# A change to a kernel

A Trainium2 kernel in raw Bass. Each change is traced through the code before it is run; then its result is given, and at the end why.

## The inputs

From the reference program:

~~~python
D_MODEL = 1024
BATCH = 1
SEQ = 256
DEPTH = 2
GRID_W = 64
CTX_LEN = 256
D_MIX = D_MODEL
HEAD_DIM = 64
ATT_W = D_MIX // 2
N_HEADS = ATT_W // HEAD_DIM
N_KV_HEADS = 2
GQA_GROUP = N_HEADS // N_KV_HEADS
KV_W = N_KV_HEADS * HEAD_DIM
CONV_W = D_MIX // 4
FOUR_W = D_MIX - ATT_W - CONV_W
FOUR_HEADS = 4
FOUR_HEAD_DIM = FOUR_W // FOUR_HEADS
CONV_K = 31
WINDOW = 128
BLOCK = 128
ROPE_BASE = 10000.0
EPS = 1e-6
NEG_INF = -1e30
SPLITS = (ATT_W, KV_W, KV_W, ATT_W, CONV_W, CONV_W, CONV_W, FOUR_W, FOUR_W)
IN_W = ATT_W + 2 * KV_W + ATT_W + 3 * CONV_W + 2 * FOUR_W
DEPTH_2 = 1
ROPE_THETA = 10000.0
RMS_EPS = 1e-6
Q_BLOCK = 128
A_HEADS = 8
A_KV_HEADS = 2
IDX_HEADS = 4
IDX_DIM = 64
TOPK_MAX = 256
B_PATTERNS = ((128, 1), (512, 4), (2048, 16))
B_N_GROUPS = 3
B_HEADS = 8
MEM_LEN = 256
M_HEADS = 4
M_HEAD_DIM = 128
BRANCH_WIDTH = 512
N_BRANCHES = 3
MOE_GROUPS = 4
EXPERTS_PER_GROUP = 4
N_EXPERTS = 16
MOE_TOPK = 2
EXPERT_HIDDEN = 512
IN_WIDTH = 6212
def setup_inputs(seed=0):
    out = dict(first_inputs(seed))
    for name, value in second_inputs(seed + 1).items():
        if name != "x":
            out[name + "_2"] = value
    return out
def setup_inputs(seed=0):
    import zlib
    import numpy as np
    out = dict(_drawn_inputs(seed))
    spreads = {}
    factors = {'attn_sink': 8.0,
     'conv_b': 3.333,
     'conv_ln_g': 4.75,
     'conv_ln_b': 3.989,
     'b_four': 4.503,
     'g_mem_2': 8.0,
     'b_gate_2': 2.725,
     'b_group_2': 29.84,
     'b_sub_2': 43.792,
     'g_final_2': 7.774,
     'g_ffn_2': 6.942}
    for name, (base, spread) in spreads.items():
        noise = np.random.default_rng([zlib.crc32(name.encode()), seed]).standard_normal(out[name].shape)
        drawn = base * np.exp(spread * noise) if base else spread * noise
        out[name] = jnp.asarray(drawn.astype(out[name].dtype))
    for name, factor in factors.items():
        out[name] = (out[name] * factor).astype(out[name].dtype)
    return out
~~~

## The kernel

This version passes the check below. Parts that the changes do not touch are left out, as marked.

~~~python
from contextlib import ExitStack
import numpy as np
import concourse.bass as bass
from concourse import mybir
ALU = mybir.AluOpType
ACT = mybir.ActivationFunctionType
AX = mybir.AxisListType
F32 = mybir.dt.float32
P = 128
D = 1024
KT = D // P
SEQ = 256
TT = SEQ // P
# ... lines 14 to 22 left out
IN1 = 20
AQ, AK, AV, IQ, IK, BQ, BK, BV, MQ = 0, 4, 5, 6, 8, 9, 21, 33, 45
IN2 = 49
MK, MV = IN2, IN2 + 4
# ... lines 27 to 32 stand in the diff
SLOTS = 6
BASE = PADDED // UNIT
PAIR_UNITS = 12
PAIRS = N_EXP // 2
# ... lines 37 to 70 left out
def constants():
    f = np.float32
    c0, c1, c2 = np.zeros((P, N_C0), f), np.zeros((P, N_C1), f), np.zeros((P, N_C2), f)
# ... lines 74 to 114 left out
def build(nc, w_stream, x_in, mem_in, cols_in, wfour_in, wsmall_in, c0_in, c1_in, c2_in, out):
    ctx = ExitStack()
    with ctx:
        def sb(name, shape):
            return ctx.enter_context(nc.sbuf_tensor(name, shape, F32))
        def sem(name):
            return ctx.enter_context(nc.semaphore(name))
        ring = sb("ring", [P, SLOTS, UNIT, KT * P])
        X = sb("X", [P, 2, KT, SEQ])
        H = sb("H", [P, 2, KT, SEQ])
        PR = sb("PR", [P, 2 * IN1, SEQ])
        UN = sb("UN", [P, 4352])
        Y = sb("Y", [P, 16, SEQ])
        RS = sb("RS", [P, 512])
        RI = sb("RI", [P, 512])
        MOD = sb("MOD", [P, DEPTH, ADA, 2])
        GS = sb("GS", [P, KT, 2])
        SC = sb("SC", [P, KT, 2])
# ... lines 133 to 136 left out
        S = sb("S", [P, 2, 772])
# ... lines 138 to 140 left out
        c0 = sb("c0", [P, N_C0])
# ... lines 142 to 177 left out
        MK1 = E1[:, 6800:6832].rearrange("p (t n) -> p t n", t=TT)
        CN = E1[:, 6832:6840]
        lin = [ctx.enter_context(nc.psum_tensor(f"lin{i}", [P, 512], F32)) for i in range(2)]
        aux = [ctx.enter_context(nc.psum_tensor(f"aux{i}", [P, 512], F32)) for i in range(2)]
# ... lines 182 to 189 stand in the diff
        bias_ready, probs_ready, sink_in = (sem(n) for n in ("bias_ready", "probs_ready", "sink_in"))
        silu_c, sinks_ready, pads_ready = sem("silu_c"), sem("sinks_ready"), sem("pads_ready")
        sq_ready, sq_used = sem("sq_ready"), sem("sq_used")
        dve_step = sem("dve_step")
        roped, conv_done, conv_sq, conv_norm, conv_act = (
            sem(n) for n in ("roped", "conv_done", "conv_sq", "conv_norm", "conv_act"))
        idx_mask, merged, gains_ready = sem("idx_mask"), sem("merged"), sem("gains_ready")
        NORMS = ["l0", "l1", "fin1", "mix", "mem", "ffn", "fin2"]
        normed = {n: sem(f"normed_{n}") for n in NORMS}
        shifted = {n: sem(f"shifted_{n}") for n in ("l0", "l1")}
        route_a, route_b, places_from = sem("route_logits"), sem("route_exp"), sem("places_from")
        rows_turned = sem("rows_turned")
        (e_first, e_third, e_silu, e_hidden, e_turned, e_hid_in, e_gathered, e_te_in, e_y, e_y_lo, e_y_hi, e_sel, e_sw,
         e_swt, e_swt_in, e_out, e_added, pairs_in) = (sem(n) for n in (
             "e_first", "e_third", "e_silu", "e_hidden", "e_turned", "e_hid_in", "e_gathered", "e_te_in", "e_y", "e_y_lo",
             "e_y_hi", "e_sel", "e_sw", "e_swt", "e_swt_in", "e_out", "e_added", "pairs_in"))
        def col(name, i=0, n=1):
            a = COL[name][0] + i
            return cols[:, a:a + n]
# ... lines 209 to 257 left out
        turn = {}
# ... lines 259 to 262 left out
        def _(pe):
            mm, tr = nc.tensor.matmul, nc.tensor.transpose
            at = {"lin": 0, "aux": 0, "block": 0, "sq": 0, "owed": 0, "open": 0}
            def lin_bank(key=None):
                n = at["lin"]
                if n >= 2:
                    pe.wait_ge(lin_taken, n - 1)
                at["lin"] += 1
                if key is not None:
                    turn[key] = n
                return lin[n % 2]
            def aux_bank(key=None):
                n = at["aux"]
                if n >= 2:
                    pe.wait_ge(aux_taken, n - 1)
# ... lines 278 to 281 left out
            def frees(m):
                if at["owed"]:
                    at["owed"] -= 1
                    m.then_inc(unit_free, 1)
            def unit_of_weights():
                u = at["block"] // UNIT
                at["block"] += UNIT
                at["owed"], at["open"] = at["owed"] + at["open"], 0
                pe.wait_ge(unit_in[u % SLOTS], 16 * (u // SLOTS + 1))
                return ring[:, u % SLOTS, :, :].rearrange("p b (k n) -> p (b k) n", n=512)
# ... lines 292 to 299 left out
            def product(dst, rhs, wait_k=None):
                w = block_of_weights()
                for k in range(KT):
                    if wait_k:
                        wait_k(k)
                    m = mm(dst, w[:, k, :], rhs(k), start=k == 0, stop=k == KT - 1)
                    if k < KT - 1:
                        frees(m)
                return m
            def mean_square(name, ns):
                bank = lin_bank(name)
                for k in range(KT):
                    pe.wait_ge(sq_ready, at["sq"] * KT + k + 1)
# ... lines 313 to 334 stand in the diff
                for j in range(3):
                    if j:
                        pe.wait_ge(rows_turned, 2 * layer + j)
                    q = slice(32 * j, 32 * j + 2)
                    for r in range(2):
                        for c in range(4):
                            t = 12 * r + 4 * j + c
                            m = tr(bank[:, 2 * t:2 * t + 2], S[q, r, 1 + c * P:1 + (c + 1) * P], t0("ident")[q, 32 * j:32 * j + 2])
                    if j < 2:
                        m.then_inc(rows_turned, 1)
                m.then_inc(lin_ready, 1)
            def rotate(key, src, n_done):
                pe.wait_ge(lin_taken, n_done + 1)
                mm(aux_bank(("rot", key))[:, 0:SEQ], cb[:, 0:P], src, start=True, stop=True).then_inc(aux_ready, 1)
            def turn_tile(key, n_done, v, n):
                pe.wait_ge(lin_taken, n_done + 1)
                bank = aux_bank(("turn", key))
                for j in range(n):
                    m = tr(bank[:, j * P:(j + 1) * P], SQ[:, v % 2, j * P:(j + 1) * P], t0("ident"))
                m.then_inc(aux_ready, 1)
            def attention(name):
                items = STAGES[name]
                for i in range(len(items) + 2):
# ... lines 358 to 367 left out
                    if 1 <= i <= len(items):
# ... lines 369 to 371 left out
                        for j in range(nk):
# ... lines 373 to 375 left out
                            if j % 4 == 3 or j == nk - 1:
                                m.then_inc(lin_ready, 1)
                        T_LAST[g] = at["lin"] - 1
                    if i >= 2:
                        it, g = items[i - 2], first[name] + i - 2
                        pe.wait_ge(lin_taken, T_LAST[g] + 1)
# ... lines 382 to 384 left out
                        for j, v in enumerate(it["vs"]):
                            m = mm(bank[:, 0:v.shape[-1]], PT[:, g % 2, j * P:(j + 1) * P], v, start=j == 0, stop=j == nk - 1)
                        m.then_inc(aux_ready, 1)
            def outputs_turned(name, key, base, ns):
                pe.wait_ge(aux_taken, V_TURN[first[name] + len(STAGES[name]) - 1] + 1)
                for j in range(4):
                    bank = aux_bank((key, j))
# ... lines 392 to 401 stand in the diff
                if layer:
                    mean_square(L, 2)
                later, v = None, 0
                for t in range(IN1):
                    both = layer == 0 or t in (KK, VV)
                    n = 512 if both else 256
                    bank = lin_bank((L, t))
                    product(bank[:, 0:n], (lambda k: H[:, 0:2, k, :]) if both else (lambda k: H[:, 0, k, :]),
                            (lambda k: pe.wait_ge(shifted[L], 2 * k + 2)) if t == 0 else None).then_inc(lin_ready, 1)
                    if later:
                        later()
                        later = None
                    if t == KK or QQ <= t < FU:
                        later = lambda t=t: rotate((L, t), P1[:, t, 0, :], turn[L, t])
# ... lines 416 to 421 stand in the diff
                for t in range(2):
                    m = mm(bank[:, 0:n], t0("ones_c"), CV[:, t, 0:ns, :], start=t == 0, stop=t == 1)
                m.then_inc(aux_ready, 1)
                pe.wait_ge(aux_taken, turn["turn", (L, FU + 1)] + 1)
                for s in range(ns):
                    for f in range(2):
                        bank = aux_bank((L, "dft", s, f))
                        for t in range(TT):
                            m = mm(bank[:, :], FT[:, s * TT + t, f * P:(f + 1) * P], t1(f"dft{t}"), start=t == 0, stop=t == 1)
# ... lines 431 to 433 left out
                for t in range(2):
                    m = mm(bank[:, 0:n], t0("ones_c"), SQ[:, t, 0:n], start=t == 0, stop=t == 1)
                m.then_inc(lin_ready, 1)
                for f in range(2):
                    pe.wait_ge(aux_taken, turn[L, "dft", ns - 1, f] + 1)
                    bank = aux_bank((L, "mix", f))
                    mm(bank[:, 0:n], t1("bc"), CS[:, f, 0:ns, 0:256], start=True, stop=False)
                    mm(bank[:, 0:n], t1("bs"), CS[:, f, 0:ns, 256:512], start=False, stop=True).then_inc(aux_ready, 1)
                pe.wait_ge(aux_taken, turn[L, "mix", 1] + 1)
                for t in range(2):
                    bank = aux_bank((L, "four", t))
# ... lines 445 to 452 stand in the diff
                pe.wait_ge(aux_taken, turn[(L, "o"), 3] + 1)
# ... lines 454 to 472 stand in the diff
                    later = lambda t=t: rotate(("in2", t), PR[:, AT[t], :], turn["in2", t])
                    ropes += 1
                if t == BQ:
                    bank = aux_bank("iw")
                    for tt in range(TT):
                        for k in range(KT):
                            m = mm(bank[:, 4 * tt:4 * tt + 4], H[:, 0, k, tt * P:(tt + 1) * P], wsmall[:, k, 20:24],
                                   start=k == 0, stop=k == KT - 1)
                    m.then_inc(aux_ready, 1)
                if t == BQ + 2:
                    pe.wait_ge(roped, 5 * DEPTH + 8)
                    for tt in range(TT):
                        s, w = IDX_TURN + tt, P * (tt + 1)
                        pe.wait_ge(scores_taken, s - 1)
                        for h in range(4):
                            r = slice(h % 2 * HD, h % 2 * HD + HD)
                            a = h % 2 * 512 + h // 2 * w
# ... lines 490 to 508 stand in the diff
            attention("b")
            outputs_turned("b", "ob", 2, 1)
            attention("m")
            outputs_turned("m", "om", 0, 1)
            for mp in range(4):
                for t in (2 * mp, 2 * mp + 1):
                    for b in range(3):
                        bank = lin_bank(("gate", t, b))
                        product(bank[:, 0:SEQ], lambda k: H[:, 0, k, :]).then_inc(lin_ready, 1)
                if mp == 0:
                    pe.wait_ge(aux_taken, turn["om", 3] + 1)
# ... lines 520 to 534 left out
            for tt in range(TT):
                for k in range(KT):
                    pe.wait_ge(normed["ffn"], k + 1)
# ... lines 538 to 540 left out
            for tt in range(TT):
                for half in range(2):
# ... lines 543 to 545 left out
                    m.then_inc(lin_ready, 1)
# ... lines 547 to 553 left out
            mm(bank[:, 32:48], one, MK1[:, 1, :], start=False, stop=True).then_inc(aux_ready, 1)
# ... lines 555 to 562 left out
            def scatter(i):
                pe.wait_ge(e_y_lo, i + 1)
                pe.wait_ge(e_y_hi, i + 1)
                pe.wait_ge(e_swt_in, i + 1)
                for q in range(4):
                    if q >= 2:
                        pe.wait_ge(e_added, 4 * i + q - 1)
                    for b in range(2):
                        a = 2 * q + b
                        m = mm(sc[:, 1, q % 2 * 512 + b * SEQ:q % 2 * 512 + (b + 1) * SEQ], YS[:, a * P:(a + 1) * P], SWT,
                               start=True, stop=True)
                    m.then_inc(e_out, 1)
            pe.wait_ge(aux_taken, at["aux"])
            pe.wait_ge(lin_taken, at["lin"])
# ... lines 577 to 582 left out
            with pe.Fori(0, n_pairs) as i:
# ... lines 584 to 587 left out
                def both(bank, left, n_k, j0, done):
                    for half in range(n_k // 4):
                        w = [unit(j0 + 2 * half + x) for x in range(2)]
                        for k in range(4):
                            for x in range(2):
                                c = slice(x * CAP, (x + 1) * CAP)
                                last = 4 * half + k == n_k - 1
                                m = mm(bank[c, :], left[:, 4 * half + k, c], w[x][:, k, :], start=half + k == 0, stop=last)
                                if not (last and x == 1):
                                    frees(m)
                        at["owed"] += 2
                    m.then_inc(done, 1)
# ... lines 600 to 607 stand in the diff
                for k in range(4):
                    m = tr(aux[0][:, k * P:(k + 1) * P], HS[:, k * P:(k + 1) * P], t0("ident"))
                m.then_inc(e_turned, 1)
                pe.wait_ge(e_hid_in, i + 1)
# ... lines 612 to 625 left out
            for k in range(KT):
                pe.wait_ge(sq_ready, at["sq"] * KT + k + 1)
                m = mm(bank[:, 0:SEQ], t0("ones_d"), SQ[:, k % 2, 0:SEQ], start=k == 0, stop=k == KT - 1)
                m.then_inc(lin_ready if k == KT - 1 else sq_used, 1)
        @block.sync
        def _(sp):
            def load(u, slot):
                src = w_stream[u] if isinstance(u, int) else w_stream[bass.ds(u, 1)].rearrange("u p b n -> (u p) b n")
                sp.dma_start(ring[:, slot, :, :], src).then_inc(unit_in[slot], 16)
# ... lines 635 to 651 left out
            sp.wait_ge(normed["fin2"], KT)
            sp.dma_start(out, H[:, 0, :, :]).then_inc(out_s, 16)
            sp.wait_ge(out_s, 16)
        @block.scalar
        def _(act):
            fn = nc.scalar.activation
            at = {"lin": 0, "sq": 0}
            def take():
                n = at["lin"]
# ... lines 661 to 675 stand in the diff
                sinks = sum(x["sink"] is not None for n_, its in STAGES.items() for x in its if first[n_] < first[name])
                for i in range(len(items) + 1):
                    if i < len(items):
                        it, g = items[i], first[name] + i
# ... lines 680 to 685 left out
                        p = S[:, g % 2, lo:1 + it["w"]]
                        fn(p, p, ACT.Exp, bias=ST[:, g % 4, 1:2], scale=it["scale"],
                           accum_out=ST[:, g % 4, 2:3]).then_inc(probs_ready, 1)
                    if i >= 1:
                        it, g = items[i - 1], first[name] + i - 1
                        if g >= 2:
                            act.wait_ge(aux_ready, V_TURN[g - 2] + 1)
                        for a in range(0, it["w"], 512):
                            b = min(a + 512, it["w"])
# ... lines 695 to 727 stand in the diff
                    bank = take()[:, 0:n * SEQ]
                    if t == VV or FU <= t < GA:
                        if v >= 2:
                            act.wait_ge(aux_ready, turn["turn", (L, FU + v - 3 if v > 2 else VV)] + 1)
                        fn(SQ[:, v % 2, 0:n * SEQ], bank, ACT.Copy).then_inc(lin_taken, 1)
                        v += 1
# ... lines 734 to 756 stand in the diff
                        act.wait_ge(aux_ready, turn["turn", ("in2", turned[v - 2])] + 1)
                    fn(SQ[:, v % 2, 0:SEQ], bank, ACT.Copy).then_inc(lin_taken, 1)
                    v += 1
                else:
                    fn(PR[:, AT[t], :], bank, ACT.Copy).then_inc(lin_taken, 1)
            for name in "abm":
                attention(name)
            for t in range(KT):
                for b in range(3):
                    fn(PR[:, 3 * t + b, :], take()[:, 0:SEQ], ACT.Sigmoid, bias=col("b_gate", b * KT + t)).then_inc(lin_taken, 1)
            squares("ffn", lambda k: X[:, 0, k, :], 1, lambda k: act.wait_ge(aux_taken, turn["out2", k] + 1))
            for tt in range(TT):
                for half in range(2):
                    fn(TK[:, tt, 512 * half:512 * half + 512], take()[:, :], ACT.Copy).then_inc(lin_taken, 1)
            act.wait_ge(route_a, 1)
            for tt in range(TT):
                r = RO[:, tt, :]
                fn(r[:, 44:48], r[:, 0:4], ACT.Exp, bias=r[:, 24:25], accum_out=r[:, 25:26])
                fn(r[:, 26:27], r[:, 27:28], ACT.Exp, bias=r[:, 28:29]).then_inc(route_b, 1)
            act.wait_ge(pairs_in, 1)
            n_pairs = act.value_load(NP[0:1, 0:1], min_val=PAIRS, max_val=PAIRS * PASSES)
            def gathered(n):
                for half in range(2):
                    act.wait_ge(e_gathered, 2 * n + half + 1)
                    fn(TE[:, 4 * half:4 * half + 4, :].rearrange("p k n -> p (k n)"), sc[:, 0, half * 512:(half + 1) * 512],
                       ACT.Copy).then_inc(e_te_in, 1)
            gathered(0)
            with act.Fori(0, n_pairs) as i:
                act.wait_ge(e_first, i + 1)
                fn(SG, lin[0][:, :], ACT.Silu).then_inc(e_silu, 1)
                gathered(i + 1)
                act.wait_ge(e_turned, i + 1)
                fn(HT.rearrange("p k n -> p (k n)"), aux[0][:, :], ACT.Copy).then_inc(e_hid_in, 1)
                act.wait_ge(e_y, 2 * i + 1)
                fn(YS[:, 0:512], aux[1][:, :], ACT.Copy).then_inc(e_y_lo, 1)
            act.wait_ge(e_added, 4 * n_pairs + 4)
            for k in range(KT):
                if k >= 2:
                    act.wait_ge(sq_used, (KT - 1) * at["sq"] + k - 1)
                fn(SQ[:, k % 2, 0:SEQ], X[:, 0, k, :], ACT.Square).then_inc(sq_ready, 1)
            act.wait_ge(lin_ready, at["lin"] + 1)
            fn(RS[:, 0:SEQ], lin[0][:, 0:SEQ], ACT.Sqrt, bias=col("eps")).then_inc(lin_taken, 1)
        @block.gpsimd
        def _(pool):
# ... lines 801 to 804 left out
            for name in ("l0", "l1"):
                for i, it in enumerate(STAGES[name]):
# ... lines 807 to 809 left out
                    nc.gpsimd.tensor_copy(S[:, g % 2, 0:1], SK[:, it["sink"]:it["sink"] + 1]).then_inc(sink_in, 1)
        @block.vector
        def _(dve):
            v = nc.vector
            at = {"aux": 0, "step": 0}
            def step(ins):
                at["step"] += 1
                ins.then_inc(dve_step, 1)
                return at["step"]
            def after(n):
                dve.wait_ge(dve_step, n)
            def take(key=None):
                n = at["aux"]
                assert key is None or turn[key] == n, (key, turn[key], n)
                at["aux"] += 1
                dve.wait_ge(aux_ready, n + 1)
                return aux[n % 2]
            def norm(name, src, dst, gain, ns):
                n = ns * SEQ
                dve.wait_ge(lin_taken, turn[name] + 1)
                after(step(v.reciprocal(RI[:, 0:n], RS[:, 0:n])))
                for k in range(KT):
                    for s in range(ns):
                        v.scalar_tensor_tensor(out=dst(k, s), in0=src(k, s), scalar=gain(k, s), in1=RI[:, s * SEQ:(s + 1) * SEQ],
                                               op0=ALU.mult, op1=ALU.mult).then_inc(normed[name], 1)
                dve.wait_ge(normed[name], ns * KT)
            def modulation(layer):
                dve.wait_ge(lin_taken, turn["mod", layer] + 1)
                for s in range(2):
                    n = step(v.tensor_tensor(MOD[:, layer, :, s], MOD[:, layer, :, s], col(f"b_ada{layer}", 0, ADA), ALU.add))
                return n
# ... lines 841 to 855 left out
            def attention(name):
                items = STAGES[name]
                for i in range(len(items) + 2):
                    if i < len(items):
# ... lines 860 to 868 left out
                        v.tensor_scalar(st[:, 1:2], st[:, 0:1], -it["scale"], None, ALU.mult).then_inc(bias_ready, 1)
                    if i >= 2:
# ... lines 871 to 875 left out
                        v.tensor_scalar(it["o"], bank[:, 0:it["o"].shape[-1]], st[:, 3:4], None, ALU.mult).then_inc(aux_taken, 1)
            dve.wait_ge(cols_in_s, 16)
            v.tensor_scalar(SK[:, :], col("sink", 0, 16), float(HD) ** 0.5, None, ALU.mult).then_inc(sinks_ready, 1)
            n_mod = modulation(0)
            for layer in range(DEPTH):
                L = f"l{layer}"
# ... lines 882 to 884 left out
                if layer == 0:
                    dve.wait_ge(x_in_s, 16)
                norm(L, lambda k, s: X[:, s, k, :], lambda k, s: H[:, s, k, :], lambda k, s: GS[:, k, s:s + 1], 2)
                dve.wait_ge(lin_taken, turn[L, CA + 1] + 1)
# ... lines 889 to 893 left out
                def conv(n_taps):
                    for _ in range(min(n_taps, len(taps))):
# ... lines 896 to 900 left out
                        else:
                            ins = v.scalar_tensor_tensor(out=CV[:, t, 0:ns, :], in0=u, scalar=w, in1=CV[:, t, 0:ns, :],
# ... lines 903 to 907 left out
                for t in [KK, VV, QQ, QQ + 1, QQ + 2, QQ + 3, FU, FU + 1]:
                    conv(7)
                    if t == VV:
                        bank = take(("turn", (L, t)))
                        v.tensor_copy(VT.rearrange("p t n -> p (t n)"), bank[:, :]).then_inc(aux_taken, 1)
                    elif t >= FU:
                        bank = take(("turn", (L, t)))
                        v.tensor_copy(FT[:, 0:2 * ns, (t - FU) * P:(t - FU + 1) * P],
                                      bank[:, 0:n].rearrange("p (j n) -> p j n", n=P)).then_inc(aux_taken, 1)
                    else:
                        dve.wait_ge(lin_taken, turn[L, t] + 1)
# ... lines 919 to 921 left out
                for t in range(2):
                    ins = v.tensor_tensor(CV[:, t, 0:ns, :], CV[:, t, 0:ns, :], bank[:, 0:n].rearrange("p (s n) -> p s n", s=ns), ALU.subtract)
                ins.then_inc(aux_taken, 1)
                dve.wait_ge(aux_taken, at["aux"])
                for t in range(2):
                    ins = v.tensor_tensor(SQ[:, t, 0:n].rearrange("p (s n) -> p s n", s=ns), CV[:, t, 0:ns, :], CV[:, t, 0:ns, :], ALU.mult)
                ins.then_inc(conv_sq, 1)
                for s in range(ns):
                    for f in range(2):
                        v.tensor_copy(CS[:, f, s, :], take((L, "dft", s, f))[:, :]).then_inc(aux_taken, 1)
                dve.wait_ge(lin_taken, turn[L, "var"] + 1)
                after(step(v.reciprocal(RI[:, 0:n], RS[:, 0:n])))
                for t in range(2):
                    ins = v.tensor_tensor(CV[:, t, 0:ns, :], CV[:, t, 0:ns, :], RI[:, 0:n].rearrange("p (s n) -> p s n", s=ns), ALU.mult)
                ins.then_inc(conv_norm, 1)
                for f in range(2):
                    v.tensor_copy(FF[:, f, 0:ns, :], take((L, "mix", f))[:, 0:n].rearrange("p (s n) -> p s n", s=ns)).then_inc(aux_taken, 1)
                dve.wait_ge(lin_taken, turn[L, GF + 1] + 1)
                for t in range(2):
                    bank = take((L, "four", t))
                    v.scalar_tensor_tensor(out=YB[:, 6 + t, 0:ns, :], in0=bank[:, 0:n].rearrange("p (s n) -> p s n", s=ns),
                                           scalar=col(f"b_four{layer}", t), in1=P1[:, GF + t, 0:ns, :],
                                           op0=ALU.add, op1=ALU.mult).then_inc(aux_taken, 1)
                for t in range(2):
                    dve.wait_ge(conv_act, 2 * layer + t + 1)
                    v.tensor_tensor(YB[:, 4 + t, 0:ns, :], CV[:, t, 0:ns, :], P1[:, GC + t, 0:ns, :], ALU.mult)
                if layer == 0:
                    n_mod = modulation(1)
                attention(L)
                for j in range(4):
# ... lines 952 to 957 stand in the diff
                        ins = v.scalar_tensor_tensor(out=X[:, s, t, :], in0=bank[:, s * SEQ:(s + 1) * SEQ],
# ... lines 959 to 973 stand in the diff
                elif BV <= t < MQ:
                    v.tensor_copy(BVT[:, :, (t - BV) * P:(t - BV + 1) * P],
                                  take(("turn", key))[:, 0:SEQ].rearrange("p (t n) -> p t n", t=TT)).then_inc(aux_taken, 1)
                elif t >= MV:
# ... lines 978 to 983 stand in the diff
                    v.tensor_copy(IW[:, :, 0:4], take("iw")[:, 0:8].rearrange("p (t n) -> p t n", t=TT)).then_inc(aux_taken, 1)
                    dve.wait_ge(aux_taken, at["aux"])
                if t == BQ + 1:
# ... lines 987 to 1007 left out
                if t == BQ + 1 + TOPK // 8:
                    for tt in range(TT):
                        w = P * (tt + 1)
                        after(step(v.tensor_scalar(MA[:, tt, 0:w], DS[:, tt, 0:w], GONE, NEG, ALU.not_equal, ALU.mult)))
                        ins = v.tensor_tensor(MA[:, tt, 0:w], MA[:, tt, 0:w], t2(f"causal{tt}"), ALU.add)
# ... lines 1013 to 1016 left out
            for b, name in enumerate("abm"):
                attention(name)
                for j in range(4):
                    v.tensor_copy(Y[:, 4 * b + j, :], take(("o" + name, j))[:, 0:SEQ]).then_inc(aux_taken, 1)
            for mp in range(4):
                for b in range(3):
                    for t in (2 * mp, 2 * mp + 1):
                        dve.wait_ge(lin_taken, turn["gate", t, b] + 1)
                        g = PR[:, 3 * t + b, :]
                        v.tensor_tensor(g, take(("branch", t, b))[:, 0:SEQ], g, ALU.mult).then_inc(aux_taken, 1)
                dve.wait_ge(aux_taken, at["aux"])
# ... lines 1028 to 1030 left out
                for t in (2 * mp, 2 * mp + 1):
                    v.tensor_tensor(H[:, 1, t, :], PR[:, 3 * t, :], PR[:, 3 * t + 2, :], ALU.add).then_inc(merged, 1)
            for t in range(KT):
                v.tensor_tensor(X[:, 0, t, :], take(("out2", t))[:, 0:SEQ], X[:, 0, t, :], ALU.add).then_inc(aux_taken, 1)
            dve.wait_ge(aux_taken, at["aux"])
            plain("ffn", X[:, 0], H[:, 0], "g_ffn")
            bank = take("route")
            for tt in range(TT):
                r = RO[:, tt, :]
                ins = v.tensor_tensor(r[:, 0:20], bank[:, 20 * tt:20 * tt + 20], col("b_route", 0, 20), ALU.add)
                if tt == 0:
                    step(ins)
            ins.then_inc(aux_taken, 1)
            dve.wait_ge(aux_taken, at["aux"])
# ... lines 1045 to 1098 left out
            v.memset(RO[:, 0, 94:95], 0.0).then_inc(aux_taken, 1)
            n_pairs = dve.value_load(NP[0:1, 0:1], min_val=PAIRS, max_val=PAIRS * PASSES)
            def slots(dst, n, weight, done):
                for tt in range(TT):
                    for x in range(2):
                        w = CX[:, tt, bass.ds(2 * n + x, 1)] if weight else None
                        ins = v.tensor_scalar(dst[:, tt, x * CAP:(x + 1) * CAP], t0("iota"), PX[:, tt, bass.ds(2 * n + x, 1)], w,
                                              ALU.is_equal, *([ALU.mult] if weight else []))
                ins.then_inc(done, 1)
            def add_outputs(n):
                for q in range(4):
                    dve.wait_ge(e_out, 4 * n + q + 1)
                    x = X[:, 0, 2 * q:2 * q + 2, :].rearrange("p k n -> p (k n)")
                    v.tensor_tensor(x, sc[:, 1, q % 2 * 512:q % 2 * 512 + 512], x, ALU.add).then_inc(e_added, 1)
            slots(SEL, 0, False, e_sel)
            with dve.Fori(0, n_pairs) as i:
                dve.wait_ge(e_gathered, 2 * i + 2)
                slots(SEL, i + 1, False, e_sel)
                slots(SW, i, True, e_sw)
                dve.wait_ge(e_silu, i + 1)
                dve.wait_ge(e_third, i + 1)
                v.tensor_tensor(HS, lin[1][:, :], SG, ALU.mult).then_inc(e_hidden, 1)
                add_outputs(i)
                dve.wait_ge(e_y, 2 * i + 2)
                v.tensor_copy(YS[:, 512:1024], aux[0][:, :]).then_inc(e_y_hi, 1)
                dve.wait_ge(e_swt, i + 1)
                v.tensor_copy(SWT, sc[:, 1, 512:512 + SEQ]).then_inc(e_swt_in, 1)
                dve.wait_ge(e_added, 4 * i + 4)
            add_outputs(n_pairs)
            dve.wait_ge(e_added, 4 * n_pairs + 4)
            plain("fin2", X[:, 0], H[:, 0], "g_final")
def tiles_of(w, n):
    return w.reshape(KT, P, n, P).transpose(2, 1, 0, 3).reshape(n, P, KT * P)
def rows_of(w):
    return w.reshape(4, P, 512).transpose(1, 0, 2).reshape(P, 4 * 512)
def ada_of(w):
    return np.stack([rows_of(w[h * 512:(h + 1) * 512, (3 * r + j) * 512:(3 * r + j + 1) * 512])
                     for r in range(2) for h in range(2) for j in range(3)])
# ... lines 1137 to 1141 left out
def kernel(**inputs):
# ... lines 1143 to 1148 left out
    in1 = np.concatenate([cbb, ca, k, v, q[grouped], fu, ga, gc, gf])
    o = np.cumsum([0, 512, 128, 128, 256, 64, 4, 1536, 1536, 1536, 512])
    aq, ak, av, iq, ik, iw, bq, bk, bv, mq = (np.arange(o[i], o[i + 1]) for i in range(10))
    in2 = np.concatenate([aq[grouped], ak, av, iq, ik, ik, bq, bk, bv, mq])
# ... lines 1153 to 1161 stand in the diff
        stream += [gates[b * KT + t][None] for t in (2 * mp, 2 * mp + 1) for b in range(3)]
        stream += [branches[b][mp][None] for b in range(3)]
    stream.append(tiles_of(a["w_out_2"][0], KT))
    stream.append(np.zeros((PADDED - N_HEAD_BLOCKS, P, KT * P), np.float32))
# ... lines 1166 to 1191 left out
    x_in = np.stack([a["x"][0], a["ctx"][0]]).transpose(2, 0, 1).reshape(KT, P, 2, SEQ).transpose(1, 2, 0, 3)
    mem_in = a["mem_2"][0].T.reshape(KT, P, SEQ).transpose(1, 0, 2)
# ... lines 1194 to 1196 left out
    c0, c1, c2 = constants()
# ... lines 1198 to 1208 left out
~~~

## The check

Each version is built for the chip and then run in the instruction-level simulator with its race detector on. The run must end, and the outputs must be finite and agree with the reference within bounds. A version can fail by a data race, a semaphore race, a deadlock, NaN or inf, wrong values, a read of memory that it has not written, or a refusal by the build. The simulator fills memory that was never written with NaN and refuses most reads of bytes that still belong to an earlier tile.

## Change 1, to the kernel above

~~~diff
--- before.py
+++ after.py
@@ -27,6 +27,7 @@
 AT = {AQ + i: i for i in range(5)} | {IQ + i: 5 + i for i in range(3)} | {BQ + i: 8 + i for i in range(24)} \
     | {MQ + i: 32 + i for i in range(4)} | {MK + i: 36 + i for i in range(4)}
 ADA = 24
+ADA_1 = (7, 13)
 N_HEAD_BLOCKS = DEPTH * (ADA + IN1 + KT) + IN2 + 8 + ADA + 12 + KT
 PADDED = N_HEAD_BLOCKS + N_HEAD_BLOCKS % 2
 UNIT = 2
@@ -182,8 +183,8 @@
         sc = ctx.enter_context(nc.psum_tensor("sc", [P, 2, 1024], F32))
         unit_in = [sem(f"unit_in{i}") for i in range(SLOTS)]
         unit_free = sem("unit_free")
-        cols_in_s, x_in_s, consts_in, mem_in_s, c2_in_s, out_s = (
-            sem(n) for n in ("cols_in", "x_in", "consts_in", "mem_in", "c2_in", "out_stored"))
+        cols_in_s, c0_in_s, x_in_s, consts_in, mem_in_s, c2_in_s, out_s = (
+            sem(n) for n in ("cols_in", "c0_in", "x_in", "consts_in", "mem_in", "c2_in", "out_stored"))
         lin_ready, lin_taken = sem("lin_ready"), sem("lin_taken")
         aux_ready, aux_taken = sem("aux_ready"), sem("aux_taken")
         scores_ready, scores_taken = sem("scores_ready"), sem("scores_taken")
@@ -313,22 +314,21 @@
                     m = mm(bank[:, 0:ns * SEQ], t0("ones_d"), SQ[:, k % 2, 0:ns * SEQ], start=k == 0, stop=k == KT - 1)
                     m.then_inc(lin_ready if k == KT - 1 else sq_used, 1)
                 at["sq"] += 1
-            def modulation(layer):
-                for r in range(2):
-                    bank = lin_bank(("ada", layer, r))
-                    for half in range(2):
-                        w = [unit_of_weights() for _ in range(3)]
-                        for k in range(4):
-                            for j in range(3):
-                                m = mm(bank[32 * j:32 * j + 2, :], SC[:, 4 * half + k, :], w[j][:, k, :],
-                                       start=half == 0 and k == 0, stop=half == 1 and k == 3)
-                                if half == 0 or k < 3 or j < 2:
-                                    frees(m)
-                        if half == 0:
-                            at["owed"] += 3
-                    m.then_inc(lin_ready, 1)
-                    at["owed"] += 3
-                bank = None
+            def ada_rows(layer, r):
+                bank = lin_bank(("ada", layer, r))
+                for half in range(2):
+                    w = [unit_of_weights() for _ in range(3)]
+                    for k in range(4):
+                        for j in range(3):
+                            m = mm(bank[32 * j:32 * j + 2, :], SC[:, 4 * half + k, :], w[j][:, k, :],
+                                   start=half == 0 and k == 0, stop=half == 1 and k == 3)
+                            if half == 0 or k < 3 or j < 2:
+                                frees(m)
+                    if half == 0:
+                        at["owed"] += 3
+                m.then_inc(lin_ready, 1)
+                at["owed"] += 3
+            def ada_turned(layer):
                 for r in range(2):
                     pe.wait_ge(lin_taken, turn["ada", layer, r] + 1)
                 bank = lin_bank(("mod", layer))
@@ -392,10 +392,13 @@
                     for t in range(ns * TT):
                         m = tr(bank[:, t * P:(t + 1) * P], O[:, base + t, j * P:(j + 1) * P], t0("ident"))
                     m.then_inc(aux_ready, 1)
-            pe.wait_ge(consts_in, 4 * 16)
+            pe.wait_ge(silu_c, 1)
+            ada_rows(0, 0)
+            pe.wait_ge(c0_in_s, 16)
             mean_square("l0", 2)
-            pe.wait_ge(silu_c, 1)
-            modulation(0)
+            ada_rows(0, 1)
+            ada_turned(0)
+            pe.wait_ge(consts_in, 3 * 16)
             for layer in range(DEPTH):
                 L = f"l{layer}"
                 ns = 2 if layer == 0 else 1
@@ -416,6 +419,10 @@
                     elif t == VV or FU <= t < GA:
                         later = lambda t=t, v=v: turn_tile((L, t), turn[L, t], v, 4 if t == VV else ns * TT)
                         v += 1
+                    if layer == 0 and t in ADA_1:
+                        ada_rows(1, ADA_1.index(t))
+                    if layer == 0 and t == IN1 - 1:
+                        ada_turned(1)
                 n = ns * SEQ
                 pe.wait_ge(conv_done, layer + 1)
                 bank = aux_bank((L, "mean"))
@@ -445,8 +452,8 @@
                     for f in range(2):
                         m = mm(bank[:, 0:n], wfour[:, layer, f, t * P:(t + 1) * P], FF[:, f, 0:ns, :], start=f == 0, stop=f == 1)
                     m.then_inc(aux_ready, 1)
-                if layer == 0:
-                    modulation(1)
+                if layer == 1:
+                    mean_square("mem", 1)
                 pe.wait_ge(roped, 5 * (layer + 1))
                 attention(L)
                 outputs_turned(L, (L, "o"), 0, ns)
@@ -454,19 +461,30 @@
                 for t in range(KT):
                     bank = aux_bank((L, "out", t))
                     product(bank[:, 0:n], lambda k: YB[:, k, 0:ns, :]).then_inc(aux_ready, 1)
+            def memory(t):
+                bank = lin_bank(("in2", t))
+                product(bank[:, 0:SEQ], lambda k: H[:, 1, k, :],
+                        (lambda k: pe.wait_ge(normed["mem"], k + 1)) if t == MK else None).then_inc(lin_ready, 1)
+            memory(MK)
+            memory(MK + 1)
             mean_square("fin1", 1)
+            memory(MK + 2)
+            memory(MK + 3)
             mean_square("mix", 1)
-            mean_square("mem", 1)
-            pe.wait_ge(c2_in_s, 16)
             later, v, ropes = None, 0, 5 * DEPTH
-            for t in range(IN2):
-                bank = lin_bank(("in2", t))
-                product(bank[:, 0:SEQ], lambda k: H[:, 0, k, :],
-                        (lambda k: pe.wait_ge(normed["mix"], k + 1)) if t == 0 else None).then_inc(lin_ready, 1)
+            for t in [MV, MV + 1, MV + 2, MV + 3] + list(range(IN2)):
+                if t >= MV:
+                    memory(t)
+                else:
+                    bank = lin_bank(("in2", t))
+                    product(bank[:, 0:SEQ], lambda k: H[:, 0, k, :],
+                            (lambda k: pe.wait_ge(normed["mix"], k + 1)) if t == 0 else None).then_inc(lin_ready, 1)
                 if later:
                     later()
                     later = None
-                if t == AV or BV <= t < MQ:
+                if t == 0:
+                    pe.wait_ge(c2_in_s, 16)
+                if t == AV or BV <= t < MQ or t >= MV:
                     later = lambda t=t, v=v: turn_tile(("in2", t), turn["in2", t], v, TT)
                     v += 1
                 elif t < MQ:
@@ -490,19 +508,8 @@
                             m = mm(sc[:, s % 2, a:a + w], PR[r, AT[IQ] + h // 2, tt * P:(tt + 1) * P],
                                    PR[r, AT[IK], 0:w], start=True, stop=True, skip_group_check=True)
                         m.then_inc(scores_ready, 1)
-            for t in range(MK, MK + 8):
-                bank = lin_bank(("in2", t))
-                product(bank[:, 0:SEQ], lambda k: H[:, 1, k, :],
-                        (lambda k: pe.wait_ge(normed["mem"], k + 1)) if t == MK else None).then_inc(lin_ready, 1)
-                if later:
-                    later()
-                    later = None
-                if t >= MV:
-                    later = lambda t=t, v=v: turn_tile(("in2", t), turn["in2", t], v, TT)
-                    v += 1
-            later()
             pe.wait_ge(roped, ropes)
-            pe.wait_ge(aux_taken, turn["turn", ("in2", MV + 3)] + 1)
+            pe.wait_ge(aux_taken, turn["turn", ("in2", MQ - 1)] + 1)
             pe.wait_ge(idx_mask, 1)
             attention("a")
             outputs_turned("a", "oa", 0, 1)
@@ -600,8 +607,8 @@
                 for half in range(2):
                     pe.wait_ge(e_te_in, 2 * i + half + 1)
                 both(lin[0], TE, KT, 0, e_first)
+                scatter(i)
                 both(lin[1], TE, KT, 4, e_third)
-                scatter(i)
                 pe.wait_ge(e_sel, i + 2)
                 gather()
                 pe.wait_ge(e_hidden, i + 1)
@@ -661,15 +668,15 @@
                 at["lin"] += 1
                 act.wait_ge(lin_ready, n + 1)
                 return lin[n % 2]
-            def squares(name, src, ns, ready):
+            def squares(name, src, ns, ready, between=None):
                 for k in range(KT):
                     ready(k)
+                    if k == 2 and between:
+                        between()
                     if k >= 2:
                         act.wait_ge(sq_used, (KT - 1) * at["sq"] + k - 1)
                     fn(SQ[:, k % 2, 0:ns * SEQ], src(k), ACT.Square).then_inc(sq_ready, 1)
                 at["sq"] += 1
-                if name == "mem":
-                    act.wait_ge(normed["mix"], 1)
                 fn(RS[:, 0:ns * SEQ], take()[:, 0:ns * SEQ], ACT.Sqrt, bias=col("eps")).then_inc(lin_taken, 1)
             def attention(name):
                 items = STAGES[name]
@@ -695,33 +702,37 @@
                             fn(PT[:, g % 2, a:b], take()[:, 0:b - a], ACT.Copy).then_inc(lin_taken, 1)
             act.dma_start(cols[:, :], cols_in).then_inc(cols_in_s, 16)
             act.dma_start(X[:, :, :, :], x_in).then_inc(x_in_s, 16)
-            act.dma_start(c0[:, :], c0_in).then_inc(consts_in, 16)
+            act.dma_start(c0[:, :], c0_in).then_inc(c0_in_s, 16)
             act.dma_start(cb[:, :], c1_in).then_inc(consts_in, 16)
             act.dma_start(wfour[:, :, :, :], wfour_in).then_inc(consts_in, 16)
             act.dma_start(wsmall[:, :, :], wsmall_in).then_inc(consts_in, 16)
             act.wait_ge(cols_in_s, 16)
             fn(SC.rearrange("p k s -> p (k s)"), col("c", 0, 16), ACT.Silu).then_inc(silu_c, 1)
-            def modulation(layer):
-                for r in range(2):
-                    bank = take()
-                    for j in range(3):
-                        q = slice(32 * j, 32 * j + 2)
-                        m = fn(S[q, r, 1:513], bank[q, :], ACT.Copy)
-                    m.then_inc(lin_taken, 1)
+            def ada_rows(r):
+                bank = take()
+                for j in range(3):
+                    q = slice(32 * j, 32 * j + 2)
+                    m = fn(S[q, r, 1:513], bank[q, :], ACT.Copy)
+                m.then_inc(lin_taken, 1)
+            def ada_turned(layer):
                 fn(MOD[:, layer, :, :].rearrange("p t s -> p (t s)"), take()[:, 0:2 * ADA], ACT.Copy).then_inc(lin_taken, 1)
             for layer in range(DEPTH):
                 L = f"l{layer}"
                 ns = 2 if layer == 0 else 1
                 last = (lambda k: None) if layer == 0 else (lambda k: act.wait_ge(aux_taken, turn["l0", "out", k] + 1))
                 if layer == 0:
+                    ada_rows(0)
                     act.wait_ge(x_in_s, 16)
                 squares(L, lambda k: X[:, 0:2, k, :], 2, last)
                 if layer == 0:
-                    modulation(0)
+                    ada_rows(1)
+                    ada_turned(0)
                 for k in range(KT):
                     for s in range(2):
                         act.wait_ge(normed[L], 2 * k + s + 1)
                         fn(H[:, s, k, :], H[:, s, k, :], ACT.Identity, bias=MOD[:, layer, k, s:s + 1]).then_inc(shifted[L], 1)
+                if layer == 1:
+                    act.dma_start(X[:, 1, :, :], mem_in).then_inc(mem_in_s, 16)
                 v = 0
                 for t in range(IN1):
                     n = 2 if layer == 0 or t in (KK, VV) else 1
@@ -734,23 +745,30 @@
                     else:
                         f = ACT.Sigmoid if t < CA else ACT.Silu if t >= GA else ACT.Copy
                         fn(P1[:, t, 0:n, :], bank, f).then_inc(lin_taken, 1)
+                    if layer == 0 and t in ADA_1:
+                        ada_rows(ADA_1.index(t))
+                    if layer == 0 and t == IN1 - 1:
+                        ada_turned(1)
                 n = ns * SEQ
                 fn(RS[:, 0:n], take()[:, 0:n], ACT.Sqrt, bias=col("eps")).then_inc(lin_taken, 1)
                 act.wait_ge(conv_norm, layer + 1)
                 for t in range(2):
                     v_ = CV[:, t, 0:ns, :]
                     fn(v_, v_, ACT.Silu, bias=col(f"ln_b{layer}", t), scale=col(f"ln_g{layer}", t)).then_inc(conv_act, 1)
-                if layer == 0:
-                    modulation(1)
+                if layer == 1:
+                    squares("mem", lambda k: X[:, 1, k, :], 1, lambda k: act.wait_ge(mem_in_s, 16))
                 attention(L)
-            squares("fin1", lambda k: X[:, 0, k, :], 1, lambda k: act.wait_ge(aux_taken, turn["l1", "out", k] + 1))
+            def memory_keys(j):
+                for t in (MK + j, MK + j + 1):
+                    fn(PR[:, AT[t], :], take()[:, 0:SEQ], ACT.Copy).then_inc(lin_taken, 1)
+            squares("fin1", lambda k: X[:, 0, k, :], 1, lambda k: act.wait_ge(aux_taken, turn["l1", "out", k] + 1),
+                    lambda: memory_keys(0))
             act.dma_start(cb[:, 0:N_C2], c2_in).then_inc(c2_in_s, 16)
-            act.dma_start(X[:, 1, :, :], mem_in).then_inc(mem_in_s, 16)
-            squares("mix", lambda k: X[:, 0, k, :], 1, lambda k: act.wait_ge(normed["fin1"], k + 1))
-            squares("mem", lambda k: X[:, 1, k, :], 1, lambda k: act.wait_ge(mem_in_s, 16))
+            squares("mix", lambda k: X[:, 0, k, :], 1, lambda k: act.wait_ge(normed["fin1"], k + 1),
+                    lambda: memory_keys(2))
             v = 0
-            turned = [AV] + list(range(BV, MQ)) + list(range(MV, MV + 4))
-            for t in range(MV + 4):
+            turned = list(range(MV, MV + 4)) + [AV] + list(range(BV, MQ))
+            for t in list(range(MV, MV + 4)) + list(range(IN2)):
                 bank = take()[:, 0:SEQ]
                 if t in turned:
                     if v >= 2:
@@ -952,6 +970,9 @@
                     bank = take(((L, "o"), j))
                     v.tensor_tensor(YB[:, j, 0:ns, :], bank[:, 0:n].rearrange("p (s n) -> p s n", s=ns), P1[:, GA + j, 0:ns, :],
                                     ALU.mult).then_inc(aux_taken, 1)
+                if layer == 1:
+                    dve.wait_ge(lin_taken, turn["mem"] + 1)
+                    after(step(v.reciprocal(RI[:, 0:SEQ], RS[:, 0:SEQ])))
                 for t in range(KT):
                     bank = take((L, "out", t))
                     for s in range(ns):
@@ -959,15 +980,16 @@
                                                      scalar=MOD[:, layer, 2 * KT + t, s:s + 1], in1=X[:, s, t, :],
                                                      op0=ALU.mult, op1=ALU.add)
                     ins.then_inc(aux_taken, 1)
+                    if layer == 1:
+                        v.scalar_tensor_tensor(out=H[:, 1, t, :], in0=X[:, 1, t, :], scalar=col("g_mem", t), in1=RI[:, 0:SEQ],
+                                               op0=ALU.mult, op1=ALU.mult).then_inc(normed["mem"], 1)
             def plain(name, src, dst, gain):
                 norm(name, lambda k, s: src[:, k, :], lambda k, s: dst[:, k, :], lambda k, s: col(gain, k), 1)
             dve.wait_ge(aux_taken, at["aux"])
+            dve.wait_ge(normed["mem"], KT)
             plain("fin1", X[:, 0], X[:, 0], "final_g")
-            dve.wait_ge(normed["fin1"], KT)
             plain("mix", X[:, 0], H[:, 0], "g_mix")
-            plain("mem", X[:, 1], H[:, 1], "g_mem")
-            dve.wait_ge(c2_in_s, 16)
-            for t in range(MV + 4):
+            for t in list(range(MV, MV + 4)) + list(range(IN2)):
                 key = ("in2", t)
                 if t == AV:
                     v.tensor_copy(AVT[:, :, :], take(("turn", key))[:, 0:SEQ].rearrange("p (t n) -> p t n", t=TT)).then_inc(aux_taken, 1)
@@ -978,6 +1000,8 @@
                     v.tensor_copy(MVT[:, :, (t - MV) * P:(t - MV + 1) * P],
                                   take(("turn", key))[:, 0:SEQ].rearrange("p (t n) -> p t n", t=TT)).then_inc(aux_taken, 1)
                 elif t < MQ:
+                    if t == 0:
+                        dve.wait_ge(c2_in_s, 16)
                     dve.wait_ge(lin_taken, turn[key] + 1)
                     rope(key, PR[:, AT[t], :], t2("cos"), t2("sin"))
                 if t == BQ - 1:
@@ -1153,9 +1177,12 @@
     def units(*blocks):
         b = np.concatenate(blocks)
         return b.reshape(len(b) // UNIT, UNIT, P, KT * P).transpose(0, 2, 1, 3).reshape(-1, P, UNIT * KT * P)
-    head = [ada_of(a["w_ada"][0]), units(tiles_of(a["w_in"][0][:, in1], IN1)), ada_of(a["w_ada"][1])]
+    ada_1, w_in_0 = ada_of(a["w_ada"][1]), tiles_of(a["w_in"][0][:, in1], IN1)
+    cuts = [t + 1 for t in ADA_1]
+    head = [ada_of(a["w_ada"][0]), units(w_in_0[:cuts[0]]), ada_1[:6], units(w_in_0[cuts[0]:cuts[1]]), ada_1[6:],
+            units(w_in_0[cuts[1]:])]
     stream = [tiles_of(a["w_out"][0], KT), tiles_of(a["w_in"][1][:, in1], IN1), tiles_of(a["w_out"][1], KT),
-              tiles_of(a["w_in_2"][0][:, in2], IN2), tiles_of(a["w_mem_kv_2"][0], 8)]
+              tiles_of(a["w_mem_kv_2"][0], 8), tiles_of(a["w_in_2"][0][:, in2], IN2)]
     gates = tiles_of(a["w_gate_2"][0], ADA)
     branches = [pairs_of(a["w_branch_2"][0, b]) for b in range(3)]
     for mp in range(4):
~~~

### Trace

**1. The hunks in order.**
- `ADA_1 = (7, 13)`: tile indices in layer 0's input projection.
- `c0_in_s` splits the c0 load out of `consts_in`.
- PE `modulation` becomes `ada_rows(layer, r)` and `ada_turned(layer)`; lin banks, S, `rows_turned`.
- PE prologue: new order and waits `silu_c`, `c0_in_s`, `consts_in` 48.
- PE layer 0: ada rows for layer 1 after t=7 and t=13, turned after t=19.
- PE layer 1: `mean_square("mem", 1)` before attention.
- PE part two: MK tiles around fin1/mix, MV tiles first, the `c2_in_s` wait moved, the trailing MK/MV loop gone, wait on turn MQ-1.
- PE expert loop: `scatter(i)` moves ahead of the second `both`.
- ACT: `between` in `squares`, the `normed["mix"]` wait gone, matching reorder, mem load into X[:,1] in layer 1.
- DVE: mem norm inside layer 1's output loop, new tile order, c2 wait at t=0.
- Host: stream order.

**2. Prologue.** Do PE and ACT agree on lin turns? PE: ada(0,0)=0, l0=1, ada(0,1)=2, mod=3. ACT: `ada_rows(0)`, the `take()` ending `squares`, `ada_rows(1)`, `ada_turned(0)`. They agree. The first rows read only SC and the ring, covered by `pe.wait_ge(silu_c, 1)` and `unit_in`. The ones and ident operands come after `pe.wait_ge(c0_in_s, 16)`. Three loads still increment `consts_in`, and 3*16=48 is their full sum, so no partial count is trusted. Whether an unprinted line waits on `consts_in` for 64 is not visible.

**3. Ring and stream, layer 0.** ada(0) uses 12 units, blocks 0 to 23. Tiles 0..7 take 8 blocks (4 units), then 6 ada units, tiles 8..13 (3 units), 6 ada units, tiles 14..19 (3 units). The host has `cuts` = [8, 14] and `ada_1[:6]`, `ada_1[6:]`: the same order. Three new units beside at most the open one and an owed one fit six slots. The second half needs 3 beside 3 held, with the earlier debts discharged by `frees(m)` during the first half's 12 matmuls. No stall here.

**4. S and MOD for layer 1.** Can ACT overwrite S at t=7 while PE still turns layer 0's rows? ACT has already taken the mod bank, whose `lin_ready` follows those transposes. Turning waits for `turn["ada", layer, r] + 1`, and DVE's `modulation(1)` waits for `turn["mod", 1] + 1` before attention uses S. Closed.

**5. The mem norm in layer 1.** The load into X[:,1] is issued after ACT waits `normed[L]` up to 16, so DVE's reads of X[:,1] are complete; layer 1 writes only s=0 (ns=1). RS: the mem sqrt follows `act.wait_ge(conv_norm, layer + 1)`, which follows DVE's reciprocal of the variance. The fin1 sqrt follows `aux_taken` for l1's outputs, which follow the mem reciprocal and its `after(step(...))`. The mix squares wait on `normed["fin1"]`, and the mem sqrt no longer follows the mix sqrt, so the removed `normed["mix"]` wait has no job left. SQ counts run l0, l1, mem, fin1, mix on both engines. The mem norm rewrites H[:,1] only after layer 1's attention, past PE's K/V products.

**6. Part two, lin order.** PE: MK, MK+1, fin1, MK+2, MK+3, mix, MV..MV+3, 0..48. ACT takes MK and MK+1 at k==2 of fin1, then fin1, then MK+2 and MK+3 in mix, then mix. Could PE's fin1 bank wait for ever? It needs MK taken; ACT gets there after squares k=0 and 1, which need only `aux_taken`. MK's product needs `normed["mem"]`, from DVE's output loop, which does not wait on fin1. It moves. PR[:,36..39] overlays P1 tiles 18 and 19 (GF), read before layer 1's attention.

**7. Turned tiles and c2.** PE's v gives MV 0..3, AV 4, BV 5 onwards; ACT's `turned` list is the same. The last `later` (t=44) runs at t=45, so dropping the trailing call loses none. First use of c2's rotation is at t=1, after the PE wait at t=0; DVE waits at t=0 before `t2("cos")`. Attention "a" waits `T_LAST[g] + 1` on `lin_taken`, which covers MQ+3 before "m" reads it. The 8 memory blocks now precede the 49; the sum 57 is unchanged. Where MVT lies, and what it overlaps, is in left-out lines.

**8. The expert loop: does the new place of `scatter(i)` leave its waits satisfiable?** New PE order: `both(lin[0], TE, KT, 0, e_first)`, `scatter(i)`, `both(lin[1], TE, KT, 4, e_third)`. Inside scatter, `if q >= 2: pe.wait_ge(e_added, 4 * i + q - 1)`. At i=0: q=0 and q=1 issue and raise `e_out` to 1 and 2; q=2 requires e_added ≥ 1; q=3 requires ≥ 2.

`e_added` rises in `add_outputs(n)` on DVE. In DVE's loop the order is `dve.wait_ge(e_silu, i + 1)`, `dve.wait_ge(e_third, i + 1)`, the HS product, then `add_outputs(i)`. So at i=0 the first `e_added` needs e_third ≥ 1.

The third-projection `both` raises `e_third` by its last matmul, and PE now reaches it only after `scatter(0)`. PE waits for `e_added`, DVE waits for `e_third`, and each is behind the other in its own queue.

**9. Could a starting count break the cycle?** If `e_added` started above 0, DVE's own `dve.wait_ge(e_added, 4 * i + 4)` and ACT's `4 * n_pairs + 4` would not match the n_pairs+1 calls of four increments each. They match exactly from 0. If `e_third` were primed, `dve.wait_ge(e_third, i + 1)` would not guard DVE's read of `lin[1]` for pair i. At a general i, e_added stands at 4i, and q=2 asks for 4i+1, with the same result. ACT cannot help: it increments neither. The old order issued `e_third` first, so DVE reached `add_outputs(i)` while PE waited inside scatter.

**10. Does the loop run at all?** `n_pairs` is loaded with `min_val=PAIRS`, which is 8, so trip 0 occurs. If the priming of `e_y_lo`, `e_y_hi` or `e_swt_in` (left out) were late, PE would stop even sooner.

**11. Weighing.** The moved preparation, mem norm and tile order close on printed lines. The riskiest unseen item is MVT's overlay, which is only possible. The cycle in step 8 holds on every schedule: PE stands in `scatter(0)` at q=2, DVE at `e_third` ≥ 1. The forecast is that the run stops there without ending.

Verdict before the run: it deadlocks (chance of passing: 3 in 100).

### Result

The version deadlocked.

~~~text
DeadlockException: Deadlock detected!
simulate(): machine quiescent with 15 timeline(s) still parked — deadlock:
  Core 0: PE waits for DVE, DVE waits for PE.
  The program has branches, so an instruction said to be still to come may never run.
  Core 0: PE is stuck at I-3531 (Matmult, kernel.py:579): e_added (Sem166) is 0 and must be >= 1. DVE I-7243 (TensorTensor, kernel.py:1136) would add 1, but comes 2 instructions after I-7237, where DVE is stuck; 7 more instructions would add to it.
  Core 0: DVE is stuck at I-7237 (TensorTensor, kernel.py:1144): e_third (Sem151) is 0 and must be >= 1. PE I-3559 (Matmult, kernel.py:602) would add 1, but comes 22 instructions after I-3531, where PE is stuck.
  Core 0: ACT is stuck at I-4922 (Activation, kernel.py:799): e_gathered (Sem156) is 2 and must be >= 3. PE I-3570 (Matmult, kernel.py:567) would add 1, but comes 31 instructions after I-3531, where PE is stuck; 1 more instruction would add to it.
  Core 0: PL is stuck at I-7308 (EventSemaphore, just after kernel.py:828): barrier_Pool_Activation_PE_DVE_SP_gather (Sem96) is 0 and must be >= 4. SP I-7305 (Drain, j
~~~

## Trying a fix

Step 8: PE at I-3531 is `scatter(0)` at q=2, `e_added` 0 against 1; DVE at I-7237 needs `e_third` 1, whose I-3559 follows. Keeping the early scatter requires `add_outputs(i)` before DVE's `e_third` wait, since it needs only `e_out`.

~~~diff
--- before.py
+++ after.py
@@ -1140,8 +1140,8 @@
                 slots(SEL, i + 1, False, e_sel)
                 slots(SW, i, True, e_sw)
+                add_outputs(i)
                 dve.wait_ge(e_silu, i + 1)
                 dve.wait_ge(e_third, i + 1)
                 v.tensor_tensor(HS, lin[1][:, :], SG, ALU.mult).then_inc(e_hidden, 1)
-                add_outputs(i)
                 dve.wait_ge(e_y, 2 * i + 2)
                 v.tensor_copy(YS[:, 512:1024], aux[0][:, :]).then_inc(e_y_hi, 1)
~~~

DVE now answers each `e_out` before it asks for `e_third`, so PE leaves scatter and issues the third projection. Counts stay four per call, and `e_hidden` still guards `lin[1]` and `SG`. YS and SWT are rewritten after the additions, as before. The remaining risk is a wrong value that the deadlock hid: MVT is now written earlier, and its overlay is in left-out lines. A pass is likely. Chance of passing: 83 in 100.

The patched version passed the check.

The pass confirms that the cycle is gone and, in the simulator, that values agree; the patched version was not run on a chip. This cures the fault and keeps the early scatter. It gives up the HS product running ahead of the additions: `e_hidden` now waits behind all four. The cause's "requires `add_outputs(i)`" is too strong, since q = 2 and q = 3 ask for two additions. Its "as before" holds only for `SWT` and the half of `YS` that DVE writes: ACT's half follows `e_hidden`, which the unpatched order raises ahead of the additions. The change's other hunks were not tested alone.

## Why change 1 failed

Two instruction streams cannot move when each waits for an increment that stands behind the other's wait and that nothing else makes; the order of lines in each queue decides this. Before the change, `both(lin[1], ...)` preceded `scatter(i)`, so the same DVE order was safe. A chip would be expected to hang too (not run): the Trainium skill's hang page names an unsatisfiable set of semaphore waits among the usual causes.

The trace in hindsight. The forecast was right, and step 8 decided it. Step 9 ruled out a starting count by inference; the zeros in the message confirm it.

Some points rested on left-out lines: step 10's "8" for `PAIRS` (the kernel's `N_EXP` is not printed) and its priming doubt, step 2's doubt about another `consts_in` wait, and step 7's about where MVT lies. The stop at `e_added` settles the priming for trip 0, since scatter's three opening waits were passed. The patched version's pass settles the other two doubts for the simulator only. The trace named no second fault, and the run of the patched version showed none.

To carry over. When a block that waits on another engine inside itself is moved ahead of a producer on the same queue, check that the engine raising the awaited semaphore does not first wait, directly or through another engine, for that producer; here, `e_added` against `e_third`.
